# A change to a kernel

A Trainium2 kernel in Tile. Each change is traced through the code before it is run; then its result is given, and at the end why.

## The inputs

From the reference program:

~~~python
D_MODEL = 1024
BATCH = 1
SEQ = 512
DEPTH = 2
GRID_W = 64
HEAD_DIM = 64
EPS = 1e-6
NA_HEADS = 6
NA_WIN_H = 8
NA_WIN_W = 16
A_WIDTH = NA_HEADS * HEAD_DIM
MLA_HEADS = 6
MLA_Q_RANK = 256
MLA_KV_RANK = 128
MLA_NOPE = 64
MLA_ROPE = 32
MLA_QK = MLA_NOPE + MLA_ROPE
MLA_V = 64
B_WIDTH = MLA_HEADS * MLA_V
ROPE_THETA = 10000.0
Q_BLOCK = 128
CONV_GROUPS = 4
CONV_CH = CONV_GROUPS * HEAD_DIM
CONV_W = 3
C_WIDTH = CONV_CH
D_MIX = A_WIDTH + B_WIDTH + C_WIDTH
IN_SIZES = (A_WIDTH, A_WIDTH, A_WIDTH, MLA_Q_RANK, MLA_KV_RANK, MLA_ROPE, C_WIDTH, C_WIDTH, C_WIDTH)
IN_COLS = sum(IN_SIZES)
N_EXPERTS = 16
EXPERT_FF = 1024
CAPACITY_FACTOR = 2
kernel_name = 'hybrid_natten_mla_shortconv_ec_moe'
_drawn_inputs = setup_inputs
def setup_inputs(seed: int = 0) -> dict:
    key = jax.random.key(seed)
    ks = jax.random.split(key, 22)
    f32 = jnp.float32
    def nrm(k, shape, scale):
        return jax.random.normal(k, shape, f32) * scale
    def gain(k, shape):
        return 1.0 + 0.05 * jax.random.normal(k, shape, f32)
    res_scale = (2 * DEPTH) ** -0.5
    return {
        'x': nrm(ks[0], (BATCH, SEQ, D_MODEL), 1.0),
        'norm_mix': gain(ks[1], (DEPTH, D_MODEL)),
        'w_in': nrm(ks[2], (DEPTH, D_MODEL, IN_COLS), D_MODEL ** -0.5),
        'q_norm_a': gain(ks[3], (DEPTH, HEAD_DIM)),
        'k_norm_a': gain(ks[4], (DEPTH, HEAD_DIM)),
        'rpb': nrm(ks[5], (DEPTH, NA_HEADS, 2 * NA_WIN_H - 1, 2 * NA_WIN_W - 1), 0.1),
        'cq_norm': gain(ks[6], (DEPTH, MLA_Q_RANK)),
        'w_uq': nrm(ks[7], (DEPTH, MLA_Q_RANK, MLA_HEADS * MLA_QK), MLA_Q_RANK ** -0.5),
        'ckv_norm': gain(ks[8], (DEPTH, MLA_KV_RANK)),
        'w_ukv': nrm(ks[9], (DEPTH, MLA_KV_RANK, MLA_HEADS * (MLA_NOPE + MLA_V)), MLA_KV_RANK ** -0.5),
        'q_norm_b': gain(ks[10], (DEPTH, MLA_QK)),
        'k_norm_b': gain(ks[11], (DEPTH, MLA_QK)),
        'conv_w': nrm(ks[12], (DEPTH, CONV_W, CONV_CH), CONV_W ** -0.5),
        'out_norm': gain(ks[13], (DEPTH, D_MIX)),
        'w_out': nrm(ks[14], (DEPTH, D_MIX, D_MODEL), D_MIX ** -0.5 * res_scale),
        'norm_ffn': gain(ks[15], (DEPTH, D_MODEL)),
        'w_router': nrm(ks[16], (DEPTH, D_MODEL, N_EXPERTS), D_MODEL ** -0.5),
        'b_router': nrm(ks[17], (DEPTH, N_EXPERTS), 0.01),
        'w_gate': nrm(ks[18], (DEPTH, N_EXPERTS, D_MODEL, EXPERT_FF), D_MODEL ** -0.5),
        'w_up': nrm(ks[19], (DEPTH, N_EXPERTS, D_MODEL, EXPERT_FF), D_MODEL ** -0.5),
        'w_down': nrm(ks[20], (DEPTH, N_EXPERTS, EXPERT_FF, D_MODEL), EXPERT_FF ** -0.5),
    }
def setup_inputs(seed=0):
    import zlib
    import numpy as np
    out = dict(_drawn_inputs(seed))
    spreads = {}
    factors = {'b_router': 22.387}
    for name, (base, spread) in spreads.items():
        noise = np.random.default_rng([zlib.crc32(name.encode()), seed]).standard_normal(out[name].shape)
        drawn = base * np.exp(spread * noise) if base else spread * noise
        out[name] = jnp.asarray(drawn.astype(out[name].dtype))
    for name, factor in factors.items():
        out[name] = (out[name] * factor).astype(out[name].dtype)
    return out
~~~

## The kernel

This version passes the check below. Parts that the changes do not touch are left out, as marked.

~~~python
import math
from contextlib import ExitStack
import numpy as np
import concourse.bass as bass
import concourse.tile as tile
from concourse import mybir
F32 = mybir.dt.float32
F32R = mybir.dt.float32r
BF16 = mybir.dt.bfloat16
AF = mybir.ActivationFunctionType
OP = mybir.AluOpType
AX = mybir.AxisListType
D = 1024
S = 512
L = 2
GW = 64
EPS = 1e-6
NH = 6
DH = 64
WH = 8
WW = 16
RQ = 256
RKV = 128
ROPE = 32
HALF = ROPE // 2
QK = 96
NE = 16
FF = 1024
CAP = 2 * S // NE
KC = D // 128
NJ = 4
CB = 16
IN_COLS = 2336
_P = {}
# ... lines 35 to 40 left out
NP = _np
_C = {}
# ... lines 43 to 47 left out
NCON = _nc
NEG = -1.0e30
def token_of(j, p):
    return (p // CB) * GW + CB * j + p % CB
# ... lines 52 to 72 left out
    before = [a // CB < b // CB, a // CB == b // CB, (a // CB == b // CB) & (a < b)]
    return np.concatenate([c] + before, axis=1).astype(np.float32)
MASK_AT = {0: 0, 1: 2 * CB, 2: 2 * CB, 3: 5 * CB}
KEYS_OF = {0: (0, 2), 1: (0, 3), 2: (1, 4), 3: (2, 4)}
def build(tc, x_in, pp_in, con_in, gm_in, rpb_in, w_in, w_uq, w_ukv, w_out, w_gate, w_up, w_down, out,
# ... lines 78 to 80 left out
    PE, ACT, DVE, POOL, SP = nc.tensor, nc.scalar, nc.vector, nc.gpsimd, nc.sync
    fix = ctx.enter_context(tc.tile_pool(name="fix", bufs=1))
    par = ctx.enter_context(tc.tile_pool(name="par", bufs=2))
    w2 = ctx.enter_context(tc.tile_pool(name="w2", bufs=3))
    st = ctx.enter_context(tc.tile_pool(name="st", bufs=8))
    def tmp():
        return w2.tile([128, 512], F32, name="tmp", tag="tmp")
    def stat(n, tag="stat"):
        return st.tile([128, n], F32, name=f"{tag}{n}", tag=f"{tag}{n}")
    x = fix.tile([128, NJ, D], F32, name="x")
    con = fix.tile([128, NCON], F32, name="con")
    order = fix.tile([128, 4, 128], BF16, name="order")
    eps = fix.tile([128, 1], F32, name="eps")
    lnq = fix.tile([128, 1], F32, name="lnq")
    lna = fix.tile([128, 1], F32, name="lna")
    ones = fix.tile([128, 128], F32, name="ones")
    aff = fix.tile([128, NJ, NE], F32, name="aff")
    wr = fix.tile([128, KC, NE], F32, name="wr")
    slotn = fix.tile([128, NJ, NE], F32, name="slotn")
    rots = {n: fix.tile([128, NJ, 2, HALF], F32, name=n) for n in ("qcos", "qsin", "kcos", "ksin")}
    gab = fix.tile([128, 2], F32, name="gab")
    def C(name):
        return con[:, _C[name][0]:_C[name][1]]
    ident = C("ident")
    SP.dma_start(x[:, 0, :], x_in[0])
    SP.dma_start(con, con_in[:, 0:NCON])
    DVE.memset(eps, EPS)
    DVE.memset(lnq, -0.5 * math.log(QK))
    DVE.memset(lna, -0.5 * math.log(DH))
    DVE.memset(ones, 1.0)
    before = tmp()[:, 0:384]
    POOL.dma_start(before, con_in[:, NCON:NCON + 384])
    POOL.tensor_copy(order[:, 0:3, :], before.rearrange("p (a c) -> p a c", a=3))
    POOL.memset(order[:, 3, :], 1.0)
    ACT.preload_act_table_set("natural_log_exp_and_others")
    def rstd_of(ms, n, bias=None):
        l = stat(n)
        ACT.activation(l, ms, AF.Ln, bias=eps)
        r = stat(n)
        ACT.activation(r, l, AF.Exp, scale=-0.5, bias=0.0 if bias is None else bias)
        return r
    def mm3(ps, ah, al, bh, bl, first, last):
        PE.matmul(ps, ah, bh, start=first, stop=False)
        PE.matmul(ps, al, bh, start=False, stop=False)
        PE.matmul(ps, ah, bl, start=False, stop=last)
    def f(ap):
        return ap.bitcast(F32)
    def d(name, ap):
        if dump is not None and name in dump:
            POOL.dma_start(dump[name], ap)
    def first(gen):
        while True:
            with tc.high_priority(offset=100):
                if next(gen, "end") == "end":
                    return
            yield
    def weave(main, n_main, *fills):
        todo = [(g, w) for g, n, w in fills for _ in range(n)]
        total = sum(w for _, w in todo)
        done, at = 0.0, 0
        for i, _ in enumerate(first(main)):
            while at < len(todo) and done < (i + 1) * total / n_main:
                next(todo[at][0], None)
                done += todo[at][1]
                at += 1
        for g, _ in todo[at:]:
            next(g, None)
        for g, _, _ in fills:
            for _ in g:
                pass
    class Reg:
        def __init__(self, pool, name, n, dt):
            self.t = pool.tile([128, n], dt, name=name, tag=name)
        def __call__(self, off, n, parts=128):
            return self.t[0:parts, off:off + n]
    def psum(pool, tag, bufs):
        return lambda: pool.tile([128, 512], F32, name=tag, tag=tag, bufs=bufs)
    F = Reg(fix, "fmix", 6912, F32)
    xr = F(0, 4096).rearrange("p (j c) -> p j c", j=NJ)
    xsT, hT = (F(4096 + 1024 * i, 1024).rearrange("p (k s) -> p k s", k=KC) for i in range(2))
# ... lines 161 to 164 left out
    def layer(l):
        PSUM = bass.MemoryType.PSUM
        with tc.tile_pool(name="mix", bufs=1, reuse_waits="tile") as pool, \
                tc.tile_pool(name="mixw", bufs=1, reuse_waits="tile") as W:
            pp = mixer(l, pool, W, PSUM)
        with tc.tile_pool(name="moe", bufs=1, reuse_waits="tile") as pool, ExitStack() as ctx2:
            moe(l, pool, PSUM, pp, ctx2)
    def mixer(l, M, W, PSUM):
        def ptile():
            return W.tile([128, 512], F32, name="P", tag="P", bufs=7)
        def ftile():
            return W.tile([128, 512], F32, name="tmf", tag="tmf", bufs=2)
# ... lines 177 to 179 left out
        qk = [Reg(M, "qk0", 4096, F32R), Reg(M, "qk1", 4096, F32R)]
        fraw = Reg(M, "fraw", 2048, F32)
        qk.append(Reg(M, "qk2", 4096, F32R))
        hnH, hnL = ([hn[2 * i + k // 4](k % 4 * 512, 512) for k in range(KC)] for i in range(2))
        latH = lat(0, 1536).rearrange("p (k t) -> p k t", k=3)
        latL = lat(1536, 1536).rearrange("p (k t) -> p k t", k=3)
        gm = F(0, D)
        xns = [F(1024, D), F(2048, D)]
        wqraw = F(3072, 1920)
        VB = [F(384 * j, 384) for j in range(NJ)]
        us = F(1536, 576)
        oC = [F(2112 + 512 * i, 512) for i in range(2)]
        va = F(1536, 1536).rearrange("p (j c) -> p j c", j=NJ)
        oB = [F(3072 + 512 * i, 512) for i in range(3)]
        oA = [F(512 * i, 512) for i in range(3)]
        bias = F(4608, 2304).rearrange("p (h c) -> p h c", h=NH)
        mixB = [(lat(512 * i, 512), lat(1536 + 512 * i, 512)) for i in range(3)]
        mixC = [(lat(3072 + 512 * i, 512), lat(4096 + 512 * i, 512)) for i in range(2)]
        mixA = [(qk[2](512 * i, 512), qk[2](1536 + 512 * i, 512)) for i in range(3)]
# ... lines 199 to 202 left out
        pp = par.tile([128, NP - KC * NE], F32, name="pp")
        def P(name, i=None, parts=128):
            a, b = _P[name]
            return pp[0:parts, a:b] if i is None else pp[0:parts, a + i:a + i + 1]
        def setup():
            DVE.tensor_tensor(wr, wr, P("gffn")[:, :, None].to_broadcast([128, KC, NE]), op=OP.mult)
            DVE.tensor_tensor(gab[:, 0:1], P("gqa"), P("gka"), op=OP.mult)
            DVE.tensor_tensor(gab[:, 1:2], P("gqb"), P("gkb"), op=OP.mult)
            for q_, g in (("q", "gqr"), ("k", "gkr")):
                a = _P[g][0]
                g1 = pp[:, None, a:a + HALF].to_broadcast([128, NJ, HALF])
                g2 = pp[:, None, a + HALF:a + ROPE].to_broadcast([128, NJ, HALF])
                cs = C("cos").rearrange("p (j c) -> p j c", j=NJ)
                sn = C("sin").rearrange("p (j c) -> p j c", j=NJ)
                co, si = rots[q_ + "cos"], rots[q_ + "sin"]
                DVE.tensor_tensor(co[:, :, 0, :], cs, g1, op=OP.mult)
                DVE.tensor_tensor(co[:, :, 1, :], cs, g2, op=OP.mult)
                DVE.scalar_tensor_tensor(si[:, :, 0, :], sn, -1.0, g2, op0=OP.mult, op1=OP.mult)
                DVE.tensor_tensor(si[:, :, 1, :], sn, g1, op=OP.mult)
        SP.dma_start(gm, bass.AP(tensor=gm_in.tensor, offset=gm_in.offset + l * D, ap=[[0, 128], [1, D]]))
        ctx1 = ExitStack()
        psm = ctx1.enter_context(tc.tile_pool(name="ps1", bufs=1, space=PSUM, reuse_waits="tile"))
        prj, sc, ptb, pob = (psum(psm, n_, b_) for n_, b_ in zip(("prj", "sc", "pt", "po"), (4, 2, 1, 1)))
        def norm_in(j):
            ms = stat(1)
            xn = xns[j % 2]
            ACT.activation(xn, x[:, j, :], AF.Square, scale=1.0 / 32.0, accum_out=ms)
            r = rstd_of(ms, 1)
            DVE.scalar_tensor_tensor(xn, x[:, j, :], r, gm, op0=OP.mult, op1=OP.mult)
            for h in range(2):
                ps = sc()
                for k in range(4):
                    PE.transpose(ps[:, k * 128:(k + 1) * 128],
                                 xn[:, (4 * h + k) * 128:(4 * h + k + 1) * 128], ident)
                src = ps.rearrange("p (k t) -> p k t", k=4)
                hi, lo = (hn[2 * i + h](0, 2048).rearrange("p (k t) -> p k t", k=4)[:, :, j * 128:(j + 1) * 128]
                          for i in range(2))
                ACT.copy(hi, src)
                DVE.tensor_tensor(lo, src, f(hi), op=OP.subtract)
        ring = [0]
        def wchunk(kp, segs, n, home=None):
            i = ring[0] % 2
            ring[0] += 1
            home = wring(i * 1664, 1664) if home is None else home
            raw = fraw(i * 832, 2 * n).rearrange("p (k c) -> p k c", k=2)
            c0 = 0
            for a, b in segs:
                SP.dma_start(raw[:, :, c0:c0 + b - a],
                             w_in[l, kp * 256:(kp + 1) * 256, a:b].rearrange("(k p) c -> p k c", p=128))
                c0 += b - a
            res = []
            for kk in range(2):
                hi = home[:, kk * n:(kk + 1) * n]
                lo = home[:, 832 + kk * n:832 + (kk + 1) * n]
                ACT.copy(hi, raw[:, kk, :])
                POOL.tensor_tensor(lo, raw[:, kk, :], f(hi), op=OP.subtract)
                res.append((hi, lo))
            return res
        def proj(segs, n, ps):
            for j in range(NJ):
                ps.append(prj())
# ... lines 264 to 272 left out
        def rope(q_, dst, src, j, nh):
            t = st.tile([128, 2, 3, 2, HALF], F32, name="rt", tag="rt", bufs=2)
# ... lines 275 to 280 left out
            POOL.tensor_tensor(dst.rearrange("p h (i c) -> p h i c", i=2), t[:, 0, 0:nh], t[:, 1, 0:nh], op=OP.add)
        def split_out(src, hi, lo, g=None):
            if g is None:
                ACT.copy(hi, src)
                DVE.tensor_tensor(lo, src, f(hi), op=OP.subtract)
            else:
                ACT.activation(hi, src, AF.Copy, scale=g)
                DVE.scalar_tensor_tensor(lo, src, g, f(hi), op0=OP.mult, op1=OP.subtract)
        def group_norm(bank, o, n, k0, mix):
            pn = bank()
            for i in range(n):
                sq = tmp()
                ACT.activation(sq, o[i], AF.Square)
                PE.matmul(pn, ones, sq, start=i == 0, stop=i == n - 1)
            ln = tmp()
            ACT.activation(ln, pn, AF.Ln, scale=1.0 / (n * 128), bias=eps)
            ACT.activation(ln, ln, AF.Exp, scale=-0.5)
            for i in range(n):
                DVE.scalar_tensor_tensor(o[i], o[i], P("gout", k0 + i), ln, op0=OP.mult, op1=OP.mult)
                hi, lo = mix[i]
                ACT.copy(hi, o[i])
                DVE.tensor_tensor(lo, o[i], f(hi), op=OP.subtract)
        krs = []
        def latents():
            ws = []
            for kp in range(KC // 2):
                ws += wchunk(kp, [(1152, 1568)], 416, None if kp < 2 else qk[2]((kp - 2) * 1664, 1664))
                if l == 0 and kp < NJ - 1:
                    SP.dma_start(x[:, kp + 1, :], x_in[kp + 1])
            SP.dma_start(pp, pp_in[l, :, 0:NP - KC * NE])
            SP.dma_start(wr, pp_in[l, :, NP - KC * NE:NP].rearrange("p (k e) -> p k e", k=KC))
            SP.dma_start(wqraw[:, 0:1152].rearrange("p (k c) -> p k c", k=2),
                         w_uq[l].rearrange("(k p) c -> p k c", p=128))
            SP.dma_start(wqraw[:, 1152:1920], w_ukv[l])
            for j in range(NJ):
                norm_in(j)
                ps = prj()
                t = slice(j * 128, (j + 1) * 128)
                for k, (wh, wl) in enumerate(ws):
                    mm3(ps[:, 0:416], hnH[k][:, t], hnL[k][:, t], wh, wl, k == 0, k == KC - 1)
                if j == 0:
                    setup()
                ms = stat(2)
                ln = tmp()
                ACT.activation(ln[:, 0:256], ps[:, 0:256], AF.Square, scale=1.0 / 16.0, accum_out=ms[:, 0:1])
                ACT.activation(ln[:, 256:384], ps[:, 256:384], AF.Square, scale=128.0 ** -0.5,
                               accum_out=ms[:, 1:2])
                kr = st.tile([128, 2 * ROPE + 1], F32, name="kr", tag="kr", bufs=4)
                ACT.copy(kr[:, 0:ROPE], ps[:, 384:416])
                ACT.activation(kr[:, ROPE:2 * ROPE], ps[:, 384:416], AF.Square,
                               accum_out=kr[:, 2 * ROPE:2 * ROPE + 1])
                krs.append(kr)
                r = rstd_of(ms, 2)
                DVE.tensor_scalar(ln[:, 0:256], ps[:, 0:256], r[:, 0:1], None, op0=OP.mult)
                DVE.tensor_scalar(ln[:, 256:384], ps[:, 256:384], r[:, 1:2], None, op0=OP.mult)
                pt = ptb()
                for k in range(3):
                    PE.transpose(pt[:, k * 128:(k + 1) * 128], ln[:, k * 128:(k + 1) * 128], ident)
                src = pt[:, 0:384].rearrange("p (k t) -> p k t", k=3)
                t = slice(j * 128, (j + 1) * 128)
                split_out(src, latH[:, :, t], latL[:, :, t])
                krv = kr[:, 0:ROPE].rearrange("p (h c) -> p h c", h=1)
                rope("k", krv, krv, j, 1)
            for a, b, g in ((0, 576, P("gcq", 0)), (576, 1152, P("gcq", 1)), (1152, 1920, P("gckv"))):
                ACT.activation(wqh[:, a:b], wqraw[:, a:b], AF.Copy, scale=g)
                DVE.scalar_tensor_tensor(wql[:, a:b], wqraw[:, a:b], g, f(wqh[:, a:b]), op0=OP.mult,
                                         op1=OP.subtract)
        wqh = lat(3072, 1920)
        wql = lat(4992, 1920)
        def b_prep():
            for j in range(NJ):
                t = slice(j * 128, (j + 1) * 128)
# ... lines 353 to 408 left out
        def conv():
            for cb in range(2):
                ps = [prj() for _ in range(3)]
                segs = [(1568 + s_ * 256 + cb * 128, 1568 + s_ * 256 + cb * 128 + 128) for s_ in range(3)]
                for kp in range(KC // 2):
                    ch = wchunk(kp, segs, 384)
                    for kk in range(2):
                        k = 2 * kp + kk
                        wch, wcl = ch[kk]
                        for s_ in range(3):
                            c_ = slice(s_ * 128, (s_ + 1) * 128)
                            mm3(ps[s_], wch[:, c_], wcl[:, c_], hnH[k], hnL[k], k == 0, k == KC - 1)
                        yield
                y = oC[cb]
                ACT.copy(y, ps[0])
                u = us.rearrange("p (a c) -> p a c", c=18)
                DVE.tensor_tensor(u[:, :, 1:17], ps[2].rearrange("p (a c) -> p a c", c=CB),
                                  y.rearrange("p (a c) -> p a c", c=CB), op=OP.mult)
                uv = u.rearrange("p (j r) c -> p j r c", j=NJ)
                POOL.memset(uv[:, 0, 0:1, 0:1], 0.0)
                POOL.memset(uv[:, 3, 7:8, 17:18], 0.0)
                POOL.tensor_copy(uv[:, 1:4, :, 0], uv[:, 0:3, :, 16])
                POOL.tensor_copy(uv[:, 0, 1:8, 0], uv[:, 3, 0:7, 16])
                POOL.tensor_copy(uv[:, 0:3, :, 17], uv[:, 1:4, :, 1])
                POOL.tensor_copy(uv[:, 3, 0:7, 17], uv[:, 0, 1:8, 1])
                yv = y.rearrange("p (a c) -> p a c", c=CB)
                w = [P("convw", 3 * cb + i) for i in range(3)]
                DVE.tensor_scalar(yv, u[:, :, 1:17], w[1], None, op0=OP.mult)
                DVE.scalar_tensor_tensor(yv, u[:, :, 0:16], w[0], yv, op0=OP.mult, op1=OP.add)
                DVE.scalar_tensor_tensor(yv, u[:, :, 2:18], w[2], yv, op0=OP.mult, op1=OP.add)
                DVE.tensor_tensor(y, ps[1], y, op=OP.mult)
                yield
            group_norm(prj, oC, 2, 6, mixC)
        def b_attn():
            for hp in range(3):
                for jh in range(2):
                    pn = []
                    for hh in range(2):
                        for jj in range(2):
                            j = 2 * jh + jj
                            t = slice(j * 128, (j + 1) * 128)
                            ps = sc()
                            mm3(ps, qkT(0, 0, hp)[:, hh, t], qkT(0, 1, hp)[:, hh, t], qkT(1, 0, hp)[:, hh, :],
                                qkT(1, 1, hp)[:, hh, :], True, True)
                            nm = stat(1)
                            DVE.reduce_max(nm, ps, axis=AX.X, negate=True)
                            p = ptile()
                            s_ = stat(1)
                            ACT.activation(p, ps, AF.Exp, bias=nm, accum_out=s_)
                            rl = stat(1)
                            DVE.reciprocal(rl, s_)
                            DVE.tensor_scalar(p, p, rl, None, op0=OP.mult)
                            pn.append(p)
                            yield
                    po = pob()
                    for kc in range(NJ):
                        pt = ptb()
                        for i in range(4):
                            PE.transpose(pt[:, i * 128:(i + 1) * 128], pn[i][:, kc * 128:(kc + 1) * 128], ident)
                        pT = tmp()
                        (ACT.copy if kc % 2 else DVE.tensor_copy)(pT, pt)
                        for hh in range(2):
                            h = 2 * hp + hh
                            PE.matmul(po[hh * 64:(hh + 1) * 64, 0:256], VB[kc][:, h * DH:(h + 1) * DH],
                                      pT[:, hh * 256:(hh + 1) * 256], start=kc == 0, stop=kc == NJ - 1)
                        yield
                    ACT.copy(oB[hp][:, jh * 256:(jh + 1) * 256], po[:, 0:256])
            group_norm(sc, oB, 3, 3, mixB)
        def a_prep():
            for which in range(2):
                ps = []
                yield from proj([(which * 384, which * 384 + 384)], 384, ps)
                for j in range(NJ):
                    t = slice(j * 128, (j + 1) * 128)
                    pv = ps[j][:, 0:384].rearrange("p (h c) -> p h c", h=NH)
                    sq = ftile()
                    sqv = sq[:, 0:384].rearrange("p (h c) -> p h c", h=NH)
                    ss = stat(NH, "sf")
                    ACT.activation(sqv, pv, AF.Square, scale=1.0 / 8.0)
                    DVE.reduce_sum(ss, sqv, axis=AX.X)
                    l_ = stat(NH, "sf")
                    ACT.activation(l_, ss, AF.Ln, bias=eps)
                    ACT.activation(l_, l_, AF.Exp, scale=-0.5, bias=0.0 if which else lna)
                    DVE.tensor_tensor(sqv, pv, l_[:, :, None].to_broadcast([128, NH, DH]), op=OP.mult)
                    pt = prj()
                    for b in range(3):
                        PE.transpose(pt[:, b * 128:(b + 1) * 128], sq[:, b * 128:(b + 1) * 128], ident)
                    split_out(pt[:, 0:384].rearrange("p (h t) -> p h t", h=3), qkA(which, 0)[:, :, t],
                              qkA(which, 1)[:, :, t], g=gab[:, 0:1] if which else None)
            ps = []
            yield from proj([(768, 1152)], 384, ps)
            for j in range(NJ):
                ACT.copy(va[:, j, :], ps[j][:, 0:384])
        def a_attn():
            for hp in range(3):
                bms = [{}, {}]
                po = pob()
                for j in range(NJ):
# ... lines 507 to 542 left out
                    for i in range(k1 - k0):
                        for hh in range(2):
                            h = 2 * hp + hh
                            PE.matmul(po[hh * 64:hh * 64 + 64, j * 128:(j + 1) * 128],
                                      va[:, k0 + i, h * DH:(h + 1) * DH], pts[hh][:, i * 128:(i + 1) * 128],
                                      start=i == 0, stop=i == k1 - k0 - 1)
                ACT.copy(oA[hp], po)
            group_norm(sc, oA, 3, 0, mixA)
        mixs = mixA + mixB + mixC
        home = {6: (qk[2], 0), 7: (qk[2], 2048), 3: (hn[0], 0), 4: (hn[1], 0), 5: (wring, 0), 0: (hn[2], 0),
                1: (hn[3], 0), 2: (hn[1], 0)}
        wo = {}
        def wo_load(i, k):
            raw = fraw((i % 2) * 1024, 1024)
            SP.dma_start(raw, w_out[l, k * 128:(k + 1) * 128, :])
            r_, o_ = home[k]
            hi, lo = r_(o_, 1024), r_(o_ + 1024, 1024)
            for n in range(2):
                c_ = slice(n * 512, (n + 1) * 512)
                ACT.copy(hi[:, c_], raw[:, c_])
                POOL.tensor_tensor(lo[:, c_], raw[:, c_], f(hi[:, c_]), op=OP.subtract)
            wo[k] = (hi, lo)
        def out_part(ks):
            for j in range(NJ):
                t = slice(j * 128, (j + 1) * 128)
                for n in range(2):
                    c_ = slice(n * 512, (n + 1) * 512)
                    ps = prj()
                    for i, k in enumerate(ks):
                        mm3(ps, mixs[k][0][:, t], mixs[k][1][:, t], wo[k][0][:, c_], wo[k][1][:, c_], i == 0,
                            i == len(ks) - 1)
                    DVE.tensor_tensor(x[:, j, c_], ps, x[:, j, c_], op=OP.add)
                    yield
        loads = [0]
        def out_of(*ks):
            for k in ks:
                wo_load(loads[0], k)
                loads[0] += 1
            yield
            yield from out_part(ks)
        latents()
        weave(b_prep(), 12, (conv(), 18, 1))
        weave(b_attn(), 48, (a_prep(), 12, 1))
        for r in range(8):
            ACT.dma_start(bias[r * CB:(r + 1) * CB], rpb_in[l, :, :, (7 - r) * 48:(15 - r) * 48])
        weave(a_attn(), 20, (out_of(6, 7), 9, 2), (out_of(3, 4, 5), 9, 3))
        fill_a = out_of(0, 1, 2)
        next(fill_a)
        pl = pob()
        rs = []
        def flip(j, h2):
            pt = sc()
            for k in range(4):
                c0 = (4 * h2 + k) * 128
                PE.transpose(pt[:, k * 128:(k + 1) * 128], x[:, j, c0:c0 + 128], ident)
            DVE.tensor_copy((xsT, hT)[j % 2][:, 4 * h2:4 * h2 + 4, :], pt.rearrange("p (k t) -> p k t", k=4))
        def square(j):
            ms = stat(1)
            ACT.activation(xr[:, j, :], x[:, j, :], AF.Square, scale=1.0 / 32.0, accum_out=ms)
            rs.append(rstd_of(ms, 1))
        def logits(j):
            pj = pl[:, j * NE:(j + 1) * NE]
            for k in range(KC):
                PE.matmul(pj, (xsT, hT)[j % 2][:, k, :], wr[:, k, :], start=k == 0, stop=k == KC - 1)
            lg = stat(NE)
            DVE.scalar_tensor_tensor(lg, pj, rs[j], P("brt"), op0=OP.mult, op1=OP.add)
            nm = stat(1)
            DVE.reduce_max(nm, lg, axis=AX.X, negate=True)
            s_ = stat(1)
            ACT.activation(lg, lg, AF.Exp, bias=nm, accum_out=s_)
            rl = stat(1)
            DVE.reciprocal(rl, s_)
            DVE.tensor_scalar(a32[:, j % 2, (j // 2) * NE:(j // 2 + 1) * NE], lg, rl, None, op0=OP.mult)
            POOL.tensor_copy(aff[:, j, :], a32[:, j % 2, (j // 2) * NE:(j // 2 + 1) * NE])
        def normed(j):
            if j < NJ - 1:
                POOL.tensor_scalar(xr[:, j, :], x[:, j, :], rs[j], None, op0=OP.mult)
            else:
                tc.keep_in_program_order(ACT.activation(xr[:, j, :], x[:, j, :], AF.Copy, scale=rs[j]))
        for i, _ in enumerate(fill_a):
            j = i // 2
            if i % 2:
                square(j)
            elif j:
                flip(j - 1, 0)
                flip(j - 1, 1)
                if j > 1:
                    logits(j - 2)
        flip(3, 0)
        logits(2)
        flip(3, 1)
        logits(3)
        for j in range(NJ):
            normed(j)
# ... lines 637 to 639 left out
    def moe(l, M, PSUM, pp, ctx2):
        wslots = {}
        for i in (6, 7, 8, 9, 10, 11, 13, 14, 15, 0, 1, 2, 3, 12, 16, 17, 4, 5):
            wslots[i] = M.tile([128, 2, FF], F32, name=f"w{i}", tag=f"w{i}")
        NSLOT = len(wslots)
        psm = ctx2.enter_context(tc.tile_pool(name="ps3", bufs=1, space=PSUM, reuse_waits="tile"))
        acc, wk = psum(psm, "acc", 4), psum(psm, "wk", 4)
        def P(name):
            a, b = _P[name]
            return pp[:, a:b]
# ... lines 650 to 653 left out
        for i in range(CAP // 8):
            src = work if i else p32[0:32, 0:256]
            DVE.max(srt[:, 8 * i:8 * i + 8], src)
            if i < CAP // 8 - 1:
                DVE.match_replace(work, srt[:, 8 * i:8 * i + 8], src, -1.0)
        ph = wk()
        PE.matmul(ph[0:NE, 0:CAP], ident[0:32, NE:2 * NE], srt, start=True, stop=True)
        thr = stat(1)
        mx = cnt[0:NE, 0:CAP]
        DVE.tensor_tensor(mx, srt[0:NE, :], ph[0:NE, 0:CAP][:, ::-1], op=OP.max)
        DVE.tensor_reduce(thr[0:NE], mx, axis=AX.X, op=OP.min)
        pb = wk()
        PE.transpose(pb[:, 0:NE], thr[0:NE, 0:1].to_broadcast([NE, 128]), ident[0:NE, 0:NE])
        ge = st.tile([128, NJ, 2, NE], BF16, name="ge", tag="ge", bufs=1)
        thr_b = pb[:, None, 0:NE].to_broadcast([128, NJ, NE])
        DVE.tensor_tensor(ge[:, :, 0, :], aff, thr_b, op=OP.is_gt)
        DVE.tensor_tensor(ge[:, :, 1, :], aff, thr_b, op=OP.is_equal)
        pc = wk()
        pcv = pc[:, 0:NJ * 2 * NE].rearrange("p (j a e) -> p j a e", j=NJ, a=2)
        for j in range(NJ):
            PE.matmul(pcv, order[:, 0, :], ge[:, j:j + 1].to_broadcast([128, NJ, 2, NE]), start=j == 0, stop=False)
        for j in range(NJ - 1):
            PE.matmul(pcv[:, j + 1:NJ], order[:, 1, :], ge[:, j:j + 1].to_broadcast([128, NJ - 1 - j, 2, NE]),
                      start=False, stop=False)
        for j in range(NJ):
            PE.matmul(pcv[:, :, 1, :], order[:, 3, :], ge[:, j:j + 1, 0, :].to_broadcast([128, NJ, NE]),
                      start=False, stop=False)
        PE.matmul(pcv, order[:, 2, :], ge, start=False, stop=True)
        t0, t1 = [cnt[:, 64 * i:64 * i + 64].rearrange("p (j e) -> p j e", j=NJ) for i in range(2)]
        DVE.scalar_tensor_tensor(t0, pcv[:, :, 1, :], float(CAP), ge[:, :, 1, :], op0=OP.is_lt, op1=OP.mult)
        DVE.scalar_tensor_tensor(t1, pcv[:, :, 0, :], 1.0, ge[:, :, 0, :], op0=OP.add, op1=OP.mult)
        DVE.scalar_tensor_tensor(t0, pcv[:, :, 1, :], 1.0, t0, op0=OP.add, op1=OP.mult)
        DVE.tensor_tensor(slotn, t0, t1, op=OP.add)
        d(f"aff{l}", aff)
        d(f"slotn{l}", slotn)
        wi = [0]
        def wslot():
            wi[0] += 1
            return wslots[(wi[0] - 1) % NSLOT]
        def wload(src, e0, k):
            t_ = wslot()
            SP.dma_start(t_, src[l, e0:e0 + 2, k * 128:(k + 1) * 128, :].rearrange("e p c -> p e c"))
            return t_
        for p in range(NE // 2):
            e0 = 2 * p
            og = tmp().rearrange("p (j e s) -> p j e s", j=NJ, e=2)
            DVE.tensor_tensor(og, C("iota")[:, None, None, :].to_broadcast([128, NJ, 2, CAP]),
                              slotn[:, :, e0:e0 + 2, None].to_broadcast([128, NJ, 2, CAP]), op=OP.is_equal)
            og2 = og.rearrange("p j e s -> p j (e s)")
            def gather(k0):
                pg = wk()
                for k in range(2):
                    for j in range(NJ):
                        PE.matmul(pg[:, k * 128:(k + 1) * 128], xr[:, j, (k0 + k) * 128:(k0 + k + 1) * 128], og2[:, j, :],
                                  start=j == 0, stop=j == NJ - 1)
                DVE.tensor_tensor(xsT[:, k0:k0 + 2, :], pg[:, 0:256].rearrange("p (k s) -> p k s", k=2),
                                  P("gffn")[:, k0:k0 + 2, None].to_broadcast([128, 2, 128]), op=OP.mult)
            def expert_mm(ps, lhs, src, ks=range(KC)):
                for k in ks:
                    w = wload(src, e0, k)
                    for n in range(2):
                        for e in range(2):
                            PE.matmul(ps[n][e * 64:(e + 1) * 64, :], lhs(k, e), w[:, e, n * 512:(n + 1) * 512],
                                      start=k == 0, stop=k == KC - 1)
            G = [acc(), acc()]
            gather(0)
            for k0 in range(0, KC, 2):
                if k0 + 2 < KC:
                    gather(k0 + 2)
                expert_mm(G, lambda k, e: xsT[:, k, e * 64:(e + 1) * 64], w_gate, (k0, k0 + 1))
            if p == 0:
                pt = wk()
                for j in range(NJ):
                    PE.transpose(pt[0:NE, j * 128:(j + 1) * 128], slotn[:, j, :], ident)
                ACT.copy(slotT, pt[0:NE, :])
            U = [acc(), acc()]
# ... lines 730 to 737 left out
            sel = st.tile([NE, 2, CAP], F32, name="sel", tag="sel", bufs=2)
# ... lines 739 to 750 left out
            Y = [acc(), acc()]
# ... lines 752 to 784 left out
    def cols(a):
        return np.ascontiguousarray(a.reshape(-1, 128).T)
    pps = np.zeros((L, 128, NP), np.float32)
    for l in range(L):
        def put(name, a):
            pps[l][:, _P[name][0]:_P[name][1]] = a
# ... lines 791 to 808 left out
_ORDER = ("x", "pp", "con", "norm_mix", "rpb", "w_in", "w_uq", "w_ukv", "w_out", "w_gate", "w_up", "w_down")
def kernel(**inputs):
# ... lines 811 to 813 left out
    arrays, args = {}, []
    lay = layouts(**{k: np.asarray(v) for k, v in inputs.items()})
    for name in _ORDER:
        a = np.ascontiguousarray(lay[name])
        arrays[f"in_{name}_dram"] = a
        args.append(nc.dram_tensor(f"in_{name}_dram", a.shape, mybir.dt.from_np(a.dtype), kind="ExternalInput").ap())
    out = nc.dram_tensor("out_0_dram", (NJ, 128, D), F32, kind="ExternalOutput").ap()
# ... lines 821 to 826 left out
~~~

## The check

Each version is built for the chip and then run in the instruction-level simulator with its race detector on. The run must end, and the outputs must be finite and agree with the reference within bounds. A version can fail by a data race, a semaphore race, a deadlock, NaN or inf, wrong values, a read of memory that it has not written, or a refusal by the build. The simulator fills memory that was never written with NaN and refuses most reads of bytes that still belong to an earlier tile. Tile gives a tile its slot at its first write; tiles of one tag take their slots in the order in which the code first writes them, while other ready work may be reordered; a deadlock over slots is found when the kernel is built.

## Change 1, to the kernel above

~~~diff
--- before.py
+++ after.py
@@ -103,15 +103,15 @@
         return con[:, _C[name][0]:_C[name][1]]
     ident = C("ident")
     SP.dma_start(x[:, 0, :], x_in[0])
-    SP.dma_start(con, con_in[:, 0:NCON])
     DVE.memset(eps, EPS)
     DVE.memset(lnq, -0.5 * math.log(QK))
     DVE.memset(lna, -0.5 * math.log(DH))
     DVE.memset(ones, 1.0)
-    before = tmp()[:, 0:384]
-    POOL.dma_start(before, con_in[:, NCON:NCON + 384])
-    POOL.tensor_copy(order[:, 0:3, :], before.rearrange("p (a c) -> p a c", a=3))
     POOL.memset(order[:, 3, :], 1.0)
+    def load_order():
+        before = tmp()[:, 0:384]
+        SP.dma_start(before, con_in[:, NCON:NCON + 384])
+        POOL.tensor_copy(order[:, 0:3, :], before.rearrange("p (a c) -> p a c", a=3))
     ACT.preload_act_table_set("natural_log_exp_and_others")
     def rstd_of(ms, n, bias=None):
         l = stat(n)
@@ -130,7 +130,7 @@
             POOL.dma_start(dump[name], ap)
     def first(gen):
         while True:
-            with tc.high_priority(offset=100):
+            with tc.high_priority(offset=60):
                 if next(gen, "end") == "end":
                     return
             yield
@@ -187,8 +187,8 @@
         xns = [F(1024, D), F(2048, D)]
         wqraw = F(3072, 1920)
         VB = [F(384 * j, 384) for j in range(NJ)]
-        us = F(1536, 576)
-        oC = [F(2112 + 512 * i, 512) for i in range(2)]
+        us = F(4992, 576)
+        oC = [F(1536 + 512 * i, 512) for i in range(2)]
         va = F(1536, 1536).rearrange("p (j c) -> p j c", j=NJ)
         oB = [F(3072 + 512 * i, 512) for i in range(3)]
         oA = [F(512 * i, 512) for i in range(3)]
@@ -219,7 +219,6 @@
                 DVE.tensor_tensor(co[:, :, 1, :], cs, g2, op=OP.mult)
                 DVE.scalar_tensor_tensor(si[:, :, 0, :], sn, -1.0, g2, op0=OP.mult, op1=OP.mult)
                 DVE.tensor_tensor(si[:, :, 1, :], sn, g1, op=OP.mult)
-        SP.dma_start(gm, bass.AP(tensor=gm_in.tensor, offset=gm_in.offset + l * D, ap=[[0, 128], [1, D]]))
         ctx1 = ExitStack()
         psm = ctx1.enter_context(tc.tile_pool(name="ps1", bufs=1, space=PSUM, reuse_waits="tile"))
         prj, sc, ptb, pob = (psum(psm, n_, b_) for n_, b_ in zip(("prj", "sc", "pt", "po"), (4, 2, 1, 1)))
@@ -228,7 +227,8 @@
             xn = xns[j % 2]
             ACT.activation(xn, x[:, j, :], AF.Square, scale=1.0 / 32.0, accum_out=ms)
             r = rstd_of(ms, 1)
-            DVE.scalar_tensor_tensor(xn, x[:, j, :], r, gm, op0=OP.mult, op1=OP.mult)
+            for c_ in (slice(0, 512), slice(512, 1024)):
+                DVE.scalar_tensor_tensor(xn[:, c_], x[:, j, c_], r, gm[:, c_], op0=OP.mult, op1=OP.mult)
             for h in range(2):
                 ps = sc()
                 for k in range(4):
@@ -240,11 +240,11 @@
                 ACT.copy(hi, src)
                 DVE.tensor_tensor(lo, src, f(hi), op=OP.subtract)
         ring = [0]
-        def wchunk(kp, segs, n, home=None):
+        def wchunk(kp, segs, n, home=None, raw=None):
             i = ring[0] % 2
             ring[0] += 1
             home = wring(i * 1664, 1664) if home is None else home
-            raw = fraw(i * 832, 2 * n).rearrange("p (k c) -> p k c", k=2)
+            raw = (fraw(i * 832, 2 * n) if raw is None else raw).rearrange("p (k c) -> p k c", k=2)
             c0 = 0
             for a, b in segs:
                 SP.dma_start(raw[:, :, c0:c0 + b - a],
@@ -286,12 +286,16 @@
             else:
                 ACT.activation(hi, src, AF.Copy, scale=g)
                 DVE.scalar_tensor_tensor(lo, src, g, f(hi), op0=OP.mult, op1=OP.subtract)
-        def group_norm(bank, o, n, k0, mix):
-            pn = bank()
-            for i in range(n):
+        def squares(o, tot):
+            ACT.activation(tot, o[0], AF.Square)
+            for i in range(1, len(o)):
                 sq = tmp()
                 ACT.activation(sq, o[i], AF.Square)
-                PE.matmul(pn, ones, sq, start=i == 0, stop=i == n - 1)
+                DVE.tensor_tensor(tot, tot, sq, op=OP.add)
+        def group_norm(bank, o, tot, k0, mix):
+            n = len(o)
+            pn = bank()
+            PE.matmul(pn, ones, tot, start=True, stop=True)
             ln = tmp()
             ACT.activation(ln, pn, AF.Ln, scale=1.0 / (n * 128), bias=eps)
             ACT.activation(ln, ln, AF.Exp, scale=-0.5)
@@ -300,26 +304,43 @@
                 hi, lo = mix[i]
                 ACT.copy(hi, o[i])
                 DVE.tensor_tensor(lo, o[i], f(hi), op=OP.subtract)
+        mark = {'b': 0, '67': 0}
+        def norm_later(*args):
+            group_norm(*args)
+            mark['b'] += args[1] is oB
+            yield
         krs = []
         def latents():
+            def load_gm():
+                SP.dma_start(gm, bass.AP(tensor=gm_in.tensor, offset=gm_in.offset + l * D, ap=[[0, 128], [1, D]]))
             ws = []
+            if l == 0:
+                load_gm()
+                SP.dma_start(con, con_in[:, 0:NCON])
+                busy = ptb()
+                for _ in range(15):
+                    PE.matmul(busy, order[:, 3, :], order[:, 3:4, :].to_broadcast([128, 4, 128]), start=True, stop=True)
             for kp in range(KC // 2):
-                ws += wchunk(kp, [(1152, 1568)], 416, None if kp < 2 else qk[2]((kp - 2) * 1664, 1664))
-                if l == 0 and kp < NJ - 1:
-                    SP.dma_start(x[:, kp + 1, :], x_in[kp + 1])
+                ws += wchunk(kp, [(1152, 1568)], 416, None if kp < 2 else qk[2]((kp - 2) * 1664, 1664),
+                             None if kp < 2 else F(4992 + (kp - 2) * 832, 832))
+                if l == 0:
+                    for j in ((), (1,), (2,), (3,))[kp]:
+                        SP.dma_start(x[:, j, :], x_in[j])
+                elif kp == 0:
+                    load_gm()
             SP.dma_start(pp, pp_in[l, :, 0:NP - KC * NE])
             SP.dma_start(wr, pp_in[l, :, NP - KC * NE:NP].rearrange("p (k e) -> p k e", k=KC))
             SP.dma_start(wqraw[:, 0:1152].rearrange("p (k c) -> p k c", k=2),
                          w_uq[l].rearrange("(k p) c -> p k c", p=128))
             SP.dma_start(wqraw[:, 1152:1920], w_ukv[l])
-            for j in range(NJ):
-                norm_in(j)
+            def project(j):
                 ps = prj()
                 t = slice(j * 128, (j + 1) * 128)
                 for k, (wh, wl) in enumerate(ws):
                     mm3(ps[:, 0:416], hnH[k][:, t], hnL[k][:, t], wh, wl, k == 0, k == KC - 1)
-                if j == 0:
-                    setup()
+                return ps
+            def latent(j, ps):
+                t = slice(j * 128, (j + 1) * 128)
                 ms = stat(2)
                 ln = tmp()
                 ACT.activation(ln[:, 0:256], ps[:, 0:256], AF.Square, scale=1.0 / 16.0, accum_out=ms[:, 0:1])
@@ -336,15 +357,29 @@
                 pt = ptb()
                 for k in range(3):
                     PE.transpose(pt[:, k * 128:(k + 1) * 128], ln[:, k * 128:(k + 1) * 128], ident)
-                src = pt[:, 0:384].rearrange("p (k t) -> p k t", k=3)
-                t = slice(j * 128, (j + 1) * 128)
-                split_out(src, latH[:, :, t], latL[:, :, t])
+                split_out(pt[:, 0:384].rearrange("p (k t) -> p k t", k=3), latH[:, :, t], latL[:, :, t])
                 krv = kr[:, 0:ROPE].rearrange("p (h c) -> p h c", h=1)
                 rope("k", krv, krv, j, 1)
-            for a, b, g in ((0, 576, P("gcq", 0)), (576, 1152, P("gcq", 1)), (1152, 1920, P("gckv"))):
-                ACT.activation(wqh[:, a:b], wqraw[:, a:b], AF.Copy, scale=g)
-                DVE.scalar_tensor_tensor(wql[:, a:b], wqraw[:, a:b], g, f(wqh[:, a:b]), op0=OP.mult,
-                                         op1=OP.subtract)
+            with tc.high_priority(offset=100):
+                norm_in(0)
+            ahead = 2
+            for j in range(1, ahead):
+                norm_in(j)
+            for j in range(NJ):
+                ps = project(j)
+                if j + ahead < NJ:
+                    norm_in(j + ahead)
+                if j == 0:
+                    setup()
+                latent(j, ps)
+                for i, (a, b, g) in enumerate(((0, 576, P("gcq", 0)), (576, 1152, P("gcq", 1)), (1152, 1920, P("gckv")))):
+                    if (0, 0, 1)[i] != j:
+                        continue
+                    tc.keep_in_program_order(ACT.activation(wqh[:, a:b], wqraw[:, a:b], AF.Copy, scale=g))
+                    DVE.scalar_tensor_tensor(wql[:, a:b], wqraw[:, a:b], g, f(wqh[:, a:b]), op0=OP.mult,
+                                             op1=OP.subtract)
+            if l == 0:
+                load_order()
         wqh = lat(3072, 1920)
         wql = lat(4992, 1920)
         def b_prep():
@@ -438,7 +473,7 @@
                 DVE.scalar_tensor_tensor(yv, u[:, :, 2:18], w[2], yv, op0=OP.mult, op1=OP.add)
                 DVE.tensor_tensor(y, ps[1], y, op=OP.mult)
                 yield
-            group_norm(prj, oC, 2, 6, mixC)
+            squares(oC, us[:, 0:512])
         def b_attn():
             for hp in range(3):
                 for jh in range(2):
@@ -473,7 +508,7 @@
                                       pT[:, hh * 256:(hh + 1) * 256], start=kc == 0, stop=kc == NJ - 1)
                         yield
                     ACT.copy(oB[hp][:, jh * 256:(jh + 1) * 256], po[:, 0:256])
-            group_norm(sc, oB, 3, 3, mixB)
+            squares(oB, F(0, 512))
         def a_prep():
             for which in range(2):
                 ps = []
@@ -498,7 +533,7 @@
             ps = []
             yield from proj([(768, 1152)], 384, ps)
             for j in range(NJ):
-                ACT.copy(va[:, j, :], ps[j][:, 0:384])
+                (DVE.tensor_copy if j < 2 else ACT.copy)(va[:, j, :], ps[j][:, 0:384])
         def a_attn():
             for hp in range(3):
                 bms = [{}, {}]
@@ -546,22 +581,32 @@
                             PE.matmul(po[hh * 64:hh * 64 + 64, j * 128:(j + 1) * 128],
                                       va[:, k0 + i, h * DH:(h + 1) * DH], pts[hh][:, i * 128:(i + 1) * 128],
                                       start=i == 0, stop=i == k1 - k0 - 1)
+                assert mark['b']
                 ACT.copy(oA[hp], po)
-            group_norm(sc, oA, 3, 0, mixA)
+            assert mark['67']
+            tot = tmp()
+            squares(oA, tot)
+            group_norm(sc, oA, tot, 0, mixA)
         mixs = mixA + mixB + mixC
         home = {6: (qk[2], 0), 7: (qk[2], 2048), 3: (hn[0], 0), 4: (hn[1], 0), 5: (wring, 0), 0: (hn[2], 0),
                 1: (hn[3], 0), 2: (hn[1], 0)}
         wo = {}
-        def wo_load(i, k):
-            raw = fraw((i % 2) * 1024, 1024)
-            SP.dma_start(raw, w_out[l, k * 128:(k + 1) * 128, :])
-            r_, o_ = home[k]
-            hi, lo = r_(o_, 1024), r_(o_ + 1024, 1024)
-            for n in range(2):
-                c_ = slice(n * 512, (n + 1) * 512)
-                ACT.copy(hi[:, c_], raw[:, c_])
-                POOL.tensor_tensor(lo[:, c_], raw[:, c_], f(hi[:, c_]), op=OP.subtract)
-            wo[k] = (hi, lo)
+        def wo_loads(*ks):
+            raws = []
+            for i in range(len(ks) + 1):
+                if i < len(ks):
+                    raws.append(fraw((i % 2) * 1024, 1024))
+                    SP.dma_start(raws[i], w_out[l, ks[i] * 128:(ks[i] + 1) * 128, :])
+                if i:
+                    k = ks[i - 1]
+                    r_, o_ = home[k]
+                    hi, lo = r_(o_, 1024), r_(o_ + 1024, 1024)
+                    for n in range(2):
+                        c_ = slice(n * 512, (n + 1) * 512)
+                        ACT.copy(hi[:, c_], raws[i - 1][:, c_])
+                        POOL.tensor_tensor(lo[:, c_], raws[i - 1][:, c_], f(hi[:, c_]), op=OP.subtract)
+                    wo[k] = (hi, lo)
+                yield
         def out_part(ks):
             for j in range(NJ):
                 t = slice(j * 128, (j + 1) * 128)
@@ -573,21 +618,19 @@
                             i == len(ks) - 1)
                     DVE.tensor_tensor(x[:, j, c_], ps, x[:, j, c_], op=OP.add)
                     yield
-        loads = [0]
-        def out_of(*ks):
-            for k in ks:
-                wo_load(loads[0], k)
-                loads[0] += 1
-            yield
-            yield from out_part(ks)
+            mark['67'] += ks == (6, 7)
         latents()
-        weave(b_prep(), 12, (conv(), 18, 1))
-        weave(b_attn(), 48, (a_prep(), 12, 1))
+        weave(b_prep(), 4, (conv(), 18, 1))
+        ap, wl, o1, o2, o3 = (a_prep(), wo_loads(6, 7, 3, 4, 5, 0, 1, 2), out_part((6, 7)), out_part((3, 4, 5)),
+                              out_part((0, 1, 2)))
+        weave(b_attn(), 52, (ap, 1, 1), (norm_later(sc, oC, us[:, 0:512], 6, mixC), 1, 0),
+              (ap, 12 - 1, 1))
         for r in range(8):
             ACT.dma_start(bias[r * CB:(r + 1) * CB], rpb_in[l, :, :, (7 - r) * 48:(15 - r) * 48])
-        weave(a_attn(), 20, (out_of(6, 7), 9, 2), (out_of(3, 4, 5), 9, 3))
-        fill_a = out_of(0, 1, 2)
-        next(fill_a)
+        wc = 4
+        weave(a_attn(), 40, (wl, 3, 0), (o1, 3, wc),
+              (norm_later(sc, oB, F(0, 512), 3, mixB), 1, 0), (wl, 1, 0), (o1, 5 - 3, wc), (wl, 1, 0), (o1, 4, wc),
+              (wl, 1, 0), (o2, 3, 3), (wl, 1, 0), (o2, 3, 3), (wl, 1, 0), (o2, 3, 3), (wl, 1, 0))
         pl = pob()
         rs = []
         def flip(j, h2):
@@ -600,10 +643,12 @@
             ms = stat(1)
             ACT.activation(xr[:, j, :], x[:, j, :], AF.Square, scale=1.0 / 32.0, accum_out=ms)
             rs.append(rstd_of(ms, 1))
-        def logits(j):
+        def logits(j, ks=range(KC)):
             pj = pl[:, j * NE:(j + 1) * NE]
-            for k in range(KC):
+            for k in ks:
                 PE.matmul(pj, (xsT, hT)[j % 2][:, k, :], wr[:, k, :], start=k == 0, stop=k == KC - 1)
+            if ks[-1] < KC - 1:
+                return
             lg = stat(NE)
             DVE.scalar_tensor_tensor(lg, pj, rs[j], P("brt"), op0=OP.mult, op1=OP.add)
             nm = stat(1)
@@ -619,7 +664,7 @@
                 POOL.tensor_scalar(xr[:, j, :], x[:, j, :], rs[j], None, op0=OP.mult)
             else:
                 tc.keep_in_program_order(ACT.activation(xr[:, j, :], x[:, j, :], AF.Copy, scale=rs[j]))
-        for i, _ in enumerate(fill_a):
+        for i, _ in enumerate(o3):
             j = i // 2
             if i % 2:
                 square(j)
@@ -628,8 +673,10 @@
                 flip(j - 1, 1)
                 if j > 1:
                     logits(j - 2)
+                if j == 3:
+                    logits(2, range(4))
         flip(3, 0)
-        logits(2)
+        logits(2, range(4, KC))
         flip(3, 1)
         logits(3)
         for j in range(NJ):
@@ -656,18 +703,26 @@
             DVE.max(srt[:, 8 * i:8 * i + 8], src)
             if i < CAP // 8 - 1:
                 DVE.match_replace(work, srt[:, 8 * i:8 * i + 8], src, -1.0)
+        busy = wk()
+        def keep_warm(n):
+            for _ in range(n):
+                tc.keep_in_program_order(PE.matmul(busy, order[:, 2, :], order.rearrange("p a b -> p (a b)"),
+                                                   start=True, stop=True))
+        keep_warm((22, 2, 1, 6)[0])
         ph = wk()
         PE.matmul(ph[0:NE, 0:CAP], ident[0:32, NE:2 * NE], srt, start=True, stop=True)
         thr = stat(1)
         mx = cnt[0:NE, 0:CAP]
         DVE.tensor_tensor(mx, srt[0:NE, :], ph[0:NE, 0:CAP][:, ::-1], op=OP.max)
         DVE.tensor_reduce(thr[0:NE], mx, axis=AX.X, op=OP.min)
+        keep_warm((22, 2, 1, 6)[1])
         pb = wk()
         PE.transpose(pb[:, 0:NE], thr[0:NE, 0:1].to_broadcast([NE, 128]), ident[0:NE, 0:NE])
         ge = st.tile([128, NJ, 2, NE], BF16, name="ge", tag="ge", bufs=1)
         thr_b = pb[:, None, 0:NE].to_broadcast([128, NJ, NE])
         DVE.tensor_tensor(ge[:, :, 0, :], aff, thr_b, op=OP.is_gt)
         DVE.tensor_tensor(ge[:, :, 1, :], aff, thr_b, op=OP.is_equal)
+        keep_warm((22, 2, 1, 6)[2])
         pc = wk()
         pcv = pc[:, 0:NJ * 2 * NE].rearrange("p (j a e) -> p j a e", j=NJ, a=2)
         for j in range(NJ):
@@ -679,6 +734,7 @@
             PE.matmul(pcv[:, :, 1, :], order[:, 3, :], ge[:, j:j + 1, 0, :].to_broadcast([128, NJ, NE]),
                       start=False, stop=False)
         PE.matmul(pcv, order[:, 2, :], ge, start=False, stop=True)
+        keep_warm((22, 2, 1, 6)[3])
         t0, t1 = [cnt[:, 64 * i:64 * i + 64].rearrange("p (j e) -> p j e", j=NJ) for i in range(2)]
         DVE.scalar_tensor_tensor(t0, pcv[:, :, 1, :], float(CAP), ge[:, :, 1, :], op0=OP.is_lt, op1=OP.mult)
         DVE.scalar_tensor_tensor(t1, pcv[:, :, 0, :], 1.0, ge[:, :, 0, :], op0=OP.add, op1=OP.mult)
@@ -700,14 +756,14 @@
             DVE.tensor_tensor(og, C("iota")[:, None, None, :].to_broadcast([128, NJ, 2, CAP]),
                               slotn[:, :, e0:e0 + 2, None].to_broadcast([128, NJ, 2, CAP]), op=OP.is_equal)
             og2 = og.rearrange("p j e s -> p j (e s)")
-            def gather(k0):
+            def gather(k0, nk=2):
                 pg = wk()
-                for k in range(2):
+                for k in range(nk):
                     for j in range(NJ):
                         PE.matmul(pg[:, k * 128:(k + 1) * 128], xr[:, j, (k0 + k) * 128:(k0 + k + 1) * 128], og2[:, j, :],
                                   start=j == 0, stop=j == NJ - 1)
-                DVE.tensor_tensor(xsT[:, k0:k0 + 2, :], pg[:, 0:256].rearrange("p (k s) -> p k s", k=2),
-                                  P("gffn")[:, k0:k0 + 2, None].to_broadcast([128, 2, 128]), op=OP.mult)
+                DVE.tensor_tensor(xsT[:, k0:k0 + nk, :], pg[:, 0:nk * 128].rearrange("p (k s) -> p k s", k=nk),
+                                  P("gffn")[:, k0:k0 + nk, None].to_broadcast([128, nk, 128]), op=OP.mult)
             def expert_mm(ps, lhs, src, ks=range(KC)):
                 for k in ks:
                     w = wload(src, e0, k)
@@ -716,11 +772,14 @@
                             PE.matmul(ps[n][e * 64:(e + 1) * 64, :], lhs(k, e), w[:, e, n * 512:(n + 1) * 512],
                                       start=k == 0, stop=k == KC - 1)
             G = [acc(), acc()]
-            gather(0)
-            for k0 in range(0, KC, 2):
-                if k0 + 2 < KC:
-                    gather(k0 + 2)
-                expert_mm(G, lambda k, e: xsT[:, k, e * 64:(e + 1) * 64], w_gate, (k0, k0 + 1))
+            step = 2 if p else 1
+            gather(0, step)
+            for k0 in range(0, KC, step):
+                if k0 + step < KC and step == 2:
+                    gather(k0 + step, step)
+                expert_mm(G, lambda k, e: xsT[:, k, e * 64:(e + 1) * 64], w_gate, range(k0, k0 + step))
+                if k0 + step < KC and step == 1:
+                    gather(k0 + step, step)
             if p == 0:
                 pt = wk()
                 for j in range(NJ):
~~~

### Trace

1. The hunks in order:
 - Preamble: the `con` load and the `order[:, 0:3]` load become later calls. `offset` goes from 100 to 60.
 - `us` moves to F 4992..5568 and `oC` to F 1536..2560.
 - `gm` loads in `latents`; `norm_in` multiplies in two halves.
 - `wchunk` takes a `raw`.
 - `group_norm` is split into `squares` (SBUF sum `tot`) and one matmul; `norm_later` and `mark` are added.
 - `latents` is reordered, with 15 dummy matmuls into a `pt` bank.
 - `tot` is placed at `us`, F(0,512) or `tmp`. Two of the `va` copies go to DVE.
 - `wo_loads`, `out_part` and the weave counts change.
 - `logits(2)` is cut in two.
 - In `moe`: `keep_warm` into one `wk` bank, and one-chunk gathers for p = 0.

2. `con` and `order`: who writes before the first read? The dummy matmul reads `order[:, 3, :]`, written by `POOL.memset(order[:, 3, :], 1.0)`. `ident` first serves `norm_in(0)`, after `SP.dma_start(con, ...)` in program order. `order[:, 0:3]` is read first in `moe`, by `keep_warm` and the `pcv` matmuls. `load_order()` ends layer 0's `latents`, so it comes earlier, and `order` is a `fix` tile that lasts into layer 1. The moved load goes over SP, fp32 to fp32, and POOL casts, so no DMA cast arises.

3. `busy` in `latents`: bf16 lhsT 128x128, bf16 rhs [128,4,128], fp32 output of 512 columns. That fills one 2 KiB bank, the limit the Trainium skill gives for one matmul. The output is written 2-D and the rhs is 3-D with the same 512 elements per partition; whether the builder compares ranks is not printed. The tag `pt` has one slot. `busy` has no later reader, so the slot frees before `latent(0)` writes its `pt`.

4. Layout during `latents`: `gm` 0..1024, `xns` 1024..3072, `wqraw` 3072..4992, new raws 4992..5824 (kp 2) and 5824..6656 (kp 3). F ends at 6912. Each raw has 832 columns, viewed as 2 x 416, matching n. There is no overlap. In layer 1 those bytes still hold `xr`, `xsT` and `hT` of the previous `moe`; all are one tile `fmix`, so the tracked accesses make the DMAs wait.

5. x loads: kp = 0 none, kp = 1 chunk 1, kp = 2 chunk 2, kp = 3 chunk 3; chunk 0 in the preamble. All four come before their `norm_in`. Trips: `norm_in(0)`, `norm_in(1)`; then j = 0 projects 0 and norms 2; j = 1 projects 1 and norms 3; j = 2 and 3 only project. Chunk 2 reuses `xns[0]` after the transposes of chunk 0, a tracked reuse. The selector `(0, 0, 1)[i] != j` casts pieces 0 and 1 at j = 0 and piece 2 at j = 1, so all 1920 columns of `wqh` and `wql` are written. They lie at lat 3072..6912, clear of `latH`/`latL` at 0..3072.

6. Do `oC` and its sum survive until the later norm? `conv` yields 2 x (8 + 1) = 18 times, so `squares(oC, us[:, 0:512])` runs on the 19th call, when `weave` drains. The last u reads precede it. `norm_later(sc, oC, ...)` follows one `a_prep` step in the next weave. `va` at F 1536..3072 would destroy `oC`, but it is written at the end of `a_prep`, the last of its steps. `bias` at 4608..6912 would destroy the sum, yet its DMAs come after that weave. `mixC` at lat 3072..5120 overlaps `wqh`, whose reader `b_prep` has ended. The values hold.

7. The sum of `oB` goes to F(0,512), over `VB[0]` and half of `VB[1]`. `b_attn` yields 3 x 2 x 8 = 48 times and calls `squares` only after its last `VB` read. The next writer of F(0,512) is `ACT.copy(oA[0], po)`. Is `norm_later(sc, oB, ...)` always before it? `assert mark['b']` stands directly before the copy and `mark['b']` rises only after that norm, so a wrong order stops the build instead of giving wrong numbers.

8. Can the assert fire? Weights total 9 x 4 + 9 x 3 = 63 over 40, or 1.575 per step. By hand: i = 0 runs three `wl` and one `o1` (4); i = 2 `o1` (8); i = 5 `o1` (12); i = 7, with 12 < 12.6, the `oB` norm. So 8 yields must precede the first copy. The ninth `o1` call, which sets `mark['67']`, needs 32 < 1.575(i+1), i.e. the 21st yield. The yields of `a_attn` are in lines left out. One per (j, hh) would give 8 and 24, which meets both; the count itself is not visible.

9. `wo_loads`: call i loads ks[i] and converts ks[i-1]. After three calls 6 and 7 are converted, before `o1`. Raw slot 0 is refilled at i = 2, after 6 was converted at i = 1. Six calls come before `o2`, so 3, 4 and 5 are ready. `home[2]` and `home[4]` share hn[1]: the convert of 2 is call i = 8, listed after all nine `o2` calls. `mixA` overlaps the homes of 6 and 7 in qk[2]; `assert mark['67']` guards that order. `out_part` has 8 yields, so the ninth call reaches the mark.

10. `tmp` has 3 slots: `tot`, two `sq`, then `ln`. `ln` needs a slot, and the `sq` tiles free after their DVE adds. No cycle forms. `sc` has two slots; `pn` waits at most for tiles whose readers do not depend on `pn`.

11. `logits(2)` split: `start` only at k = 0, `stop` at k = 7. The Trainium skill says a start clears written bits over the whole bank and quadrants. Between the halves only `flip(3, 0)` runs, into an `sc` bank, and `logits(3)` starts afterwards; no other group in `pl` opens. `flip(3, 0)` writes `hT`, while `logits(2)` reads `xsT`. Sound.

12. `moe`: `busy`, `ph`, `pb`, `pc` take four `wk` slots. `busy` ends with the last `keep_warm`, so the first `pg` gets a slot. For p = 0 the loop gathers k0 + 1 after the matmuls of k0; `xsT[:, k]` is written before each read, k = 0..7, with nk = 1 shapes [128,1,128]. DVE reads one PSUM operand there.

13. `squares` plus one ones-matmul equals the old sum over n matmuls, scale still 1/(128n). The DVE `va` copies read PSUM and write SBUF, which is legal.

14. Nothing printed fails. The riskiest access is the `oB` sum in F(0,512), closed by `assert mark['b']`; what remains is the unseen yield count behind both asserts and the mixed-rank dummy matmul. The forecast is a pass.

Verdict before the run: it passes the check (chance of passing: 83 in 100).

### Result

The version passed the check.

## Why change 1 passed

A near version read memory that it had not written, or went out of bounds:

~~~text
RuntimeError: Attempt to read data for sbuf tensor ksin_80 (id: 19) accessed memory that's uninitialized
~~~

From that version to this one (the hunks that bear on the fault; 6 others are left out):

~~~diff
--- before.py
+++ after.py
@@ -368,5 +370,5 @@
                 if j + ahead < NJ:
                     norm_in(j + ahead)
-                if j == 2:
+                if j == 0:
                     setup()
                 latent(j, ps)
~~~

The place that could most easily have broken is the order of `setup()` and `latent(j, ps)` in the rebuilt loop of `latents`. `setup()` is the only printed writer of `rots`: the loop over `("q", "gqr"), ("k", "gkr")` fills `co` and `si`. `latent` ends with `rope("k", krv, krv, j, 1)` on every trip, j = 0 included. The body of `rope` is partly left out, but the message names `ksin`, and the "k" call is the printed use that precedes everything else.

In this version `if j == 0: setup()` stands before `latent(j, ps)`, so `ksin` and `kcos` are written before the first rotation. Its inputs are loaded earlier in the code: `pp`, `wr` and `con` all have their DMAs before the loop.

The near version had `if j == 2:` there. On j = 0, `rope` then reads a `fix` tile nobody has written, and the simulator stops: "sbuf tensor ksin_80 (id: 19) accessed memory that's uninitialized". Dependency tracking cannot help, since the writer comes later in program order. The deciding rule comes from the code's order and the check's refusal of unwritten memory. In layer 1 the same order would find layer 0's tables and give wrong values silently (not run).

On a chip. No chip run of this version is shown, and a pass in the simulator leaves that open.

The trace in hindsight. The forecast was right, but no step closed the risk that the near version shows: step 5 ran the loop over j without placing `setup()` before `latent`'s `rope`. Step 14 rested the verdict on step 7, the sum's bytes, and left open the yield count of step 8 and the mixed-rank matmul of step 3.

Step 7, "half of `VB[1]`", is false: F(0,512) covers 128 of its 384 columns, a third. Step 11, "Between the halves only `flip(3, 0)` runs", is false: the last `out_part` step (j = 3, n = 1) and `square(3)` also come between; neither touches `pl`.

Step 8 guessed the yields of `a_attn`. The pass settles that both asserts hold and that the builder accepts the 2-D output with the 3-D operand of step 3.

To carry over. When a loop is rearranged and a one-time setup call sits under an index condition in it, list every tile that call writes and find the first trip that reads each, helper calls such as `rope` included.
